# A change to a kernel

A Trainium2 kernel in raw Bass. Each change is traced through the code before it is run; then its result is given, and at the end why.

## The inputs

From the reference program:

~~~python
D_MODEL = 2048
BATCH = 1
SEQ = 256
DEPTH = 1
HEAD_DIM = 128
N_HEADS = D_MODEL // HEAD_DIM
N_FOX_HEADS = N_HEADS // 2
N_NSA_HEADS = N_HEADS - N_FOX_HEADS
NSA_GROUP = 4
NSA_KV_HEADS = N_NSA_HEADS // NSA_GROUP
D_MIX = (N_FOX_HEADS + N_NSA_HEADS) * HEAD_DIM
CMP_BLOCK = 32
CMP_STRIDE = 16
SLC_BLOCK = 64
SLC_TOPK = 16
WINDOW = 512
Q_BLOCK = 128
D_FF = -(-8 * D_MODEL // (3 * 256)) * 256
RMS_EPS = 1e-6
NEG_INF = -1e30
FORCE_SCORE = 1e9
FOX_W = N_FOX_HEADS * HEAD_DIM
NSA_W = N_NSA_HEADS * HEAD_DIM
KV_W = NSA_KV_HEADS * HEAD_DIM
IN_SPLITS = (FOX_W, FOX_W, FOX_W, N_FOX_HEADS, NSA_W, KV_W, KV_W, KV_W, KV_W, KV_W, KV_W, 3 * N_NSA_HEADS)
IN_WIDTH = sum(IN_SPLITS)
N_ATTN_HEADS = 8
ATTN_WIDTH = N_ATTN_HEADS * HEAD_DIM
N_CONV_GROUPS = 8
CONV_CH = N_CONV_GROUPS * HEAD_DIM
MIX_WIDTH = ATTN_WIDTH + CONV_CH
IN_COLS = 3 * ATTN_WIDTH + 2 * CONV_CH
CONV_K = 31
MOBA_BLOCK = 256
MOBA_TOPK = 3
Q_CHUNK = 128
N_MOD = 6
LN_EPS = 1e-5
NEG_INF_2 = -1e30
def setup_inputs(seed=0):
    out = dict(first_inputs(seed))
    for name, value in second_inputs(seed + 1).items():
        if name != "x":
            out[name + "_2"] = value
    return out
def setup_inputs(seed=0):
    import zlib
    import numpy as np
    out = dict(_drawn_inputs(seed))
    spreads = {}
    factors = {'attn_norm': 4.545,
     'fox_q_norm': 8.0,
     'fox_k_norm': 8.0,
     'nsa_q_norm': 8.0,
     'cmp_k_norm': 8.0,
     'slc_k_norm': 8.0,
     'win_k_norm': 8.0,
     'cmp_pos_k': 28.553,
     'cmp_pos_v': 7.786,
     'ffn_norm': 3.858,
     'mix_pre_g_2': 8.0,
     'mix_post_g_2': 181.127,
     'conv_b_2': 57.04,
     'conv_ln_g_2': 171.843,
     'conv_ln_b_2': 179.377,
     'ffn_pre_g_2': 182.105,
     'ffn_post_g_2': 200.0}
    for name, (base, spread) in spreads.items():
        noise = np.random.default_rng([zlib.crc32(name.encode()), seed]).standard_normal(out[name].shape)
        drawn = base * np.exp(spread * noise) if base else spread * noise
        out[name] = __import__('jax').numpy.asarray(drawn.astype(out[name].dtype))
    for name, factor in factors.items():
        out[name] = (out[name] * factor).astype(out[name].dtype)
    return out
~~~

## The kernel

This version passes the check below. Parts that the changes do not touch are left out, as marked.

~~~python
def build_two_blocks(nc, io, out):
    import concourse.bass as bass
    from concourse import mybir
    from contextlib import ExitStack
    import itertools
    F32, F32R = mybir.dt.float32, mybir.dt.float32r
    ACT = mybir.ActivationFunctionType
    ALU = mybir.AluOpType
    AX = mybir.AxisListType
    P = 128
    T, D = io["x"].shape[1], io["x"].shape[2]
    TT = T // P
    KD = D // P
    FF = io["w_gate"].shape[2]
    HD = io["fox_q_norm"].shape[1]
    FOX_H = io["fox_forget_bias"].shape[1]
    NSA_H, NSA_G = 8, 2
    HPG = NSA_H // NSA_G
# ... lines 19 to 21 left out
    NU = KD // KPU
# ... lines 23 to 26 left out
    CONV_K, CONV_CH = io["conv_w_2"].shape[1], io["conv_w_2"].shape[2]
    CONV_G = CONV_CH // P
# ... lines 29 to 38 left out
    def chunk(w, n0, st, prev=None, k0=0, nu=NU, n_step=0, ada=None, **more):
        c = dict(w=w, n0=n0, n_step=n_step, st=st, prev=prev, k0=k0, nu=nu, C=pos["C"], U=pos["U"],
                 R=pos["R"], ada=None, keep=pending.pop() if pending else None, **more)
        if ada is not None and ada["half"] == 1:
# ... lines 43 to 50 left out
    o_ff = 3 * FOX_H * HD
    o_qn = o_ff + FOX_H
    o_kv = o_qn + NSA_H * HD
    o_gt = o_kv + 6 * NSA_G * HD
    N_SMALL = FOX_H + 3 * NSA_H
# ... lines 56 to 63 left out
    for i, (n0, cons) in enumerate(IN1):
# ... lines 65 to 71 left out
    LAST1 = prev
    SMALL_OUT = 5
    assert IN1[SMALL_OUT - 1][1][0] == "value"
    ADA_AT = (1, 2, 5, 6)
# ... lines 76 to 81 stand in the diff
        b = ada_blk[0]
        ada_blk[0] += n
        count = n_col if kind == "col" else n_row
        i = count[0]
        count[0] += n
        return [dict(kind=kind, col=col, dst=dst, blk=b, row=i, half=h, step=step) for h in range(2)]
# ... lines 88 to 102 left out
    def ffn(tag, dst, ada_list, f, prev=None):
# ... lines 104 to 108 left out
        for g, n in enumerate(groups):
# ... lines 110 to 152 left out
            for p in range(2):
# ... lines 154 to 157 left out
                for h in range(2):
# ... lines 159 to 161 left out
                    how = ("copy" if dst == "y" and g == 0 else "part", None)
# ... lines 163 to 167 left out
    col_blocks = [("col", part * D + q * CW, (i * 4 + q) * 4) for i, part in enumerate((0, 1, 3, 4))
# ... lines 169 to 173 left out
    MOD_AT = next(c for c in S_FFN1 if "loop" not in c and c["ada"] and c["ada"]["row"] >= N_MOD)
# ... lines 175 to 181 left out
    CONV_DVE = [g for g in range(CONV_G) if g not in CONV_POOL]
# ... lines 183 to 190 left out
    for i, (n0, cons) in enumerate(IN2):
# ... lines 192 to 213 left out
    for s_ in S_OUT1 + S_OUT2 + S_FFN2:
        for trip in range(s_.get("loop", 1)):
            for c_ in s_.get("body", [s_]):
                a_ = c_["ada"]
                if a_ and a_["half"] == 1:
# ... lines 219 to 233 left out
    SQ_AT = {key: n + 1 for n, key in enumerate(SQUARES)}
# ... lines 235 to 252 left out
    READ, n_free = {}, [0, 0]
# ... lines 254 to 261 left out
    for h in range(FOX_H):
        JOBS.append(dict(q="fq", k="fk", v="fv", h=h, kv=h, o=h, chunk=h, first=True, last=True, gate=None,
                         table="mask", decay=True, cmp=False))
    for h in range(NSA_H):
        for b, (k, vv) in enumerate((("ks", "vs"), ("kw", "vw"))):
            JOBS.append(dict(q="nq", k=k, v=vv, h=h, kv=h // HPG, o=FOX_H + h, chunk=FOX_H + h, first=b == 0,
                             last=b == 1, gate=3 * h + 1 + b, table="alibi", decay=False, cmp=b == 1))
    N_JOB1, N_OUT_1 = len(JOBS), FOX_H + NSA_H
# ... lines 270 to 273 left out
    with top:
# ... lines 275 to 280 left out
        def filler(name, bytes_, scope=None, side=None):
            return sb(name, [P, bytes_ // 4], F32, scope, side)
        filler("fill_left", LINE - 128)
# ... lines 284 to 288 left out
        w_small = sb("w_small", [P, KD, N_SMALL], F32, begin)
        filler("begin_fill", 8192 - 4 * (2 * P + CONV_CH + KD * N_SMALL), begin)
# ... lines 291 to 293 left out
        pick = sb("pick", [64, NSA_G, P], F32, begin)
        pick_k = sb("pick_k", [64, 64], F32, begin)
        filler("mid_fill", 4 * (KD * T - 2048 - 4 * TAB - 3 * P - 64), begin)
        blocks = [sb(n, [P, CMP_BLOCK, 2, NSA_G, CMP_STRIDE], F32R, begin) for n in ("blk_k", "blk_v")]
        begin.close()
        decays = ExitStack()
        tabs = sb("tabs", [P, FOX_H, T], F32, decays)
        filler("tabs_fill", 4 * (KD * T - FOX_H * T), decays)
        cmp_cost = sb("cmp_cost", [P, TT * NSA_H, 32], F32, decays)
        cmp_prob = sb("cmp_prob", [P, TT * NSA_H, 32], F32, decays)
        decays.close()
        mid_hi = sb("mid_hi", [P, KD, T], F32R)
        mid_lo = sb("mid_lo", [P, KD, T], F32R)
        raw = sb("raw", [P, RAW_SLOTS, KPU, CW])
        w_both = sb("w_both", [P, 2, SPLIT_SLOTS, KPU, CW], F32R)
# ... lines 309 to 316 left out
        conv_w_cols = sb("conv_w_cols", [P, CONV_G, CONV_K + 1])
        q_gain = sb("q_gain", [P, 2])
        norm_scale = sb("norm_scale", [P, 4, KD])
        norm_shift = sb("norm_shift", [P, 4, KD])
        mod_cols = sb("mod_cols", [P, 4 * KD])
        c_act = sb("c_act", [P, KD])
# ... lines 323 to 331 left out
        filler("fill_small", 416 - 4 * TT * (D // CW))
        filler("fill_right", LINE - 32, side="right")
        right = ExitStack()
        act_hi = sb("act_hi", [P, KD, T], F32R, right, "right")
        act_lo = sb("act_lo", [P, KD, T], F32R, right, "right")
# ... lines 337 to 346 left out
        conv_sq = sb("conv_sq", [P, CONV_G, T], F32, right, "right")
# ... lines 348 to 350 left out
        for n_ in ("act_hold_a", "act_hold_b"):
            sb(n_, [P, KD, T], F32, right, "right")
        A = ExitStack()
        heads = {n: sb(n, [P, k, T], F32, A) for n, k in
                 (("fq", FOX_H), ("fk", FOX_H), ("nq", NSA_H), ("kc", NSA_G), ("vc", NSA_G), ("ks", NSA_G),
                  ("kw", NSA_G))}
        vals = {n: sb(n, [P, TT, k, HD], F32, A) for n, k in (("fv", FOX_H), ("vs", NSA_G), ("vw", NSA_G))}
# ... lines 358 to 362 left out
        near = sb("near", [P, FOX_H, P], F32, A1)
        A1.close()
        ws = sb("ws", [P, KD, 2, N_SMALL], F32R, A)
        small = sb("small", [P, TT, N_SMALL], F32, A)
        forget_bias = sb("forget_bias", [P, FOX_H], F32, A)
        upper = sb("upper", [P, P], F32, A)
        mask = sb("mask", [P, T], F32, A)
        alibi = sb("alibi", [P, NSA_H, T], F32, A)
        cmp_tab = sb("cmp_tab", [P, TT, NSA_H, 32], F32, A)
        cmp_ok = sb("cmp_ok", [P, TT, 32], F32, A)
        lf = sb("lf", [P, 6, TT, FOX_H], F32, A)
        gates = sb("gates", [P, TT, 3 * NSA_H], F32, A)
        gate_e = sb("gate_e", [P, TT, 3 * NSA_H], F32, A)
# ... lines 376 to 379 left out
        cmp_min = sb("cmp_min", [P, TT * NSA_H], F32, A)
        cmp_sum = sb("cmp_sum", [P, TT * NSA_H], F32, A)
# ... lines 382 to 395 left out
        uT = sb("uT", [P, CONV_G, CONV_K - 1 + T], F32, Cs)
        convT = sb("convT", [P, CONV_G, T], F32, Cs)
        conv_part, conv_mu = zsb[:, 0, 0:T], zsb[:, 0, T:2 * T]
# ... lines 399 to 419 left out
        MISC = [bank[6], bank[7]]
# ... lines 421 to 458 left out
        gate_exp, gates_ready = sem("gate_exp"), sem("gates_ready")
        cmp_scored, cmp_shift, cmp_exp, cmp_p, cmp_pT, cmp_pT_out = (
            sem("cmp_scored"), sem("cmp_shift"), sem("cmp_exp"), sem("cmp_p"), sem("cmp_pT"), sem("cmp_pT_out"))
# ... lines 462 to 464 left out
        o_hi, o_lo = sem("o_hi"), sem("o_lo")
        uT_zero, conv_prod, conv_pool, conv_dve = sem("uT_zero"), sem("conv_prod"), sem("conv_pool"), sem("conv_dve")
        ln_part, ln_mu, ln_sub, ln_add = sem("ln_part"), sem("ln_mu"), sem("ln_sub"), sem("ln_add")
# ... lines 468 to 481 left out
        ROWS0 = [(io["attn_norm"][0].rearrange("(k p) -> k p", p=P), 0, KD),
                 (io["ffn_norm"][0].rearrange("(k p) -> k p", p=P), 16, KD),
                 (io["mix_pre_g_2"][0].rearrange("(k p) -> k p", p=P), 32, KD),
                 (io["ffn_pre_g_2"][0].rearrange("(k p) -> k p", p=P), 48, KD),
                 (io["c_2"][0].rearrange("(k p) -> k p", p=P), 64, KD),
                 (io["fox_q_norm"], 80, 1), (io["fox_k_norm"], 81, 1), (io["nsa_q_norm"], 82, 1),
                 (io["cmp_k_norm"], 83, 1), (io["slc_k_norm"], 84, 1), (io["win_k_norm"], 85, 1),
                 (io["conv_b_2"][0].rearrange("(k p) -> k p", p=P), 86, CONV_G),
                 (io["conv_ln_g_2"][0].rearrange("(k p) -> k p", p=P), 94, CONV_G),
                 (io["conv_ln_b_2"][0].rearrange("(k p) -> k p", p=P), 102, CONV_G)]
# ... lines 492 to 540 left out
        def _(sp):
            sp.dma_start(rows0[0:KD, :], ROWS0[0][0]).then_inc(gain_loaded, 16)
# ... lines 543 to 561 left out
            def ada_load(c, r, i):
# ... lines 563 to 568 left out
                k = a["half"] * 8 + 2 * i
# ... lines 570 to 572 left out
                if a["half"] == 0 and i == 0:
# ... lines 574 to 611 left out
            def load_out1(c, r):
                if c is c0:
                    sp.wait_ge(scored, FOX_H)
# ... lines 615 to 644 left out
            for n, (c0, c1) in enumerate(((0, 1024), (1024, 1536), (1536, D))):
# ... lines 646 to 649 left out
        def _(pool):
            n = [0]
            def link(ins):
                n[0] += 1
                ins.then_inc(chain_p, 1)
                pool.wait_ge(chain_p, n[0])
            for i, val in enumerate((1e-6, 1e-5, 1.0, 0.0)):
# ... lines 657 to 665 left out
            dist = alibi[:, NSA_H - 1, :]
            link(pool.iota(dist, pattern=[[-1, T]], base=P, channel_multiplier=1,
                           allow_small_or_imprecise_dtypes=True))
            for h in range(NSA_H):
                slope = 2.0 ** (-8.0 * (h + 1) / NSA_H)
                link(pool.tensor_scalar(alibi[:, h, :], dist, slope, None, ALU.mult))
                link(pool.tensor_tensor(alibi[:, h, :], alibi[:, h, :], mask[:, :], ALU.add))
            pat = [[P, TT], [0, NSA_H], [-CMP_STRIDE, 32]]
# ... lines 674 to 676 left out
            for h in range(NSA_H):
                slope = 2.0 ** (-8.0 * (h + 1) / NSA_H)
# ... lines 679 to 681 left out
            link(pool.memset(cmp_ok[:, :, :], 1.0))
            link(pool.affine_select(out=cmp_ok[:, :, :], in_=cmp_ok[:, :, :], pattern=[pat[0], pat[2]],
# ... lines 684 to 690 left out
            for h in range(FOX_H):
                r0 = 32 * (h % 4)
                link(pool.partition_broadcast(tabs[:, h, :], cumT[r0:r0 + 1, h // 4, :]))
            for h in range(FOX_H):
                link(pool.tensor_tensor(near[:, h, :], mask[:, P:T], tabs[:, h, 0:P], ALU.subtract))
                pool.tensor_tensor(tabs[:, h, :], mask[:, :], tabs[:, h, :], ALU.subtract).then_inc(decay_made, 1)
# ... lines 697 to 719 left out
            for half in range(2):
                pool.wait_ge(turn_out_a, TURNS.index(("glu", half)) + 1)
                pool.wait_ge(turn_out_d, TURNS.index(("glu", half)) + 1)
                for g in [g for g in CONV_POOL if g // 4 == half]:
                    pool.tensor_scalar(convT[:, g, :], uT[:, g, 0:T], conv_w_cols[:, g, 0:1], cols[:, 86 + g:87 + g],
# ... lines 725 to 727 left out
                for n, (k, g) in enumerate(PRODUCTS):
                    if g // 4 == half:
                        pool.wait_ge(conv_prod, n + 1)
                        pool.wait_ge(conv_pool, pool_at[g])
                        pool.tensor_tensor(convT[:, g, :], convT[:, g, :], conv_tmp[:, n % N_TMP, :],
                                           ALU.add).then_inc(conv_pool, 1)
# ... lines 734 to 748 stand in the diff
        def _(pe):
            pe.wait_ge(ident_made, 5)
            pe.wait_ge(gain_loaded, 16)
            pe.transpose(MISC[0][:, 0:KD], rows0[0:KD, :], ident[0:KD, 0:KD]).then_inc(gain_turned, 1)
            def turn_params():
# ... lines 754 to 757 left out
                for g in range(CONV_G):
# ... lines 759 to 840 left out
            def small_gemm(u):
# ... lines 842 to 844 left out
                for kk in range(KPU):
# ... lines 846 to 848 left out
                    ins = pe.matmul(MISC[0][0:2 * N_SMALL, 0:T], st, act_lo[:, k, :], start=False,
                                    stop=(k == KD - 1))
# ... lines 851 to 862 left out
            def small_fold():
                pe.wait_ge(small_folded, 1)
                for t in range(TT):
                    for part in range(2):
                        ins = pe.matmul(MISC[0][:, t * N_SMALL:(t + 1) * N_SMALL],
                                        ysb[0:2 * N_SMALL, 0, t * P:(t + 1) * P],
                                        ident[0:2 * N_SMALL, part * N_SMALL:(part + 1) * N_SMALL],
                                        start=(part == 0), stop=(part == 1))
# ... lines 871 to 897 left out
            def products(c, r, u, tiles):
# ... lines 899 to 902 left out
                def part(a, w, stop=False):
# ... lines 904 to 911 left out
                if n is not None:
                    part(hi, w_hi)
                    pe.wait_ge(lo_done, U + 1)
                    part(hi, w_lo)
                    pe.wait_ge(act_lo_done, n + u + 1)
                    return part(lo, w_hi, stop=True)
# ... lines 918 to 924 left out
                return part(hi, w_lo, stop=True)
            def gemm(c, r, before=lambda u: None, after=lambda u: None, units=None):
                C, nu = c["C"], c["nu"]
                by_tile = {TAIL["C"]: SPLIT_SLOTS}.get(C, 1) if C in BY_TILE else 0
                for u in units or range(nu):
# ... lines 930 to 936 left out
                    if c.get("first") == "mix2" and u < NU - CONV_G // KPU:
                        pe.wait_ge(o_lo, N_OUT_1 + KPU * (u + 1))
                    if c.get("first") == "mix2" and u >= NU - CONV_G // KPU:
                        pe.wait_ge(ln_lo, 1 if u < NU - CONV_G // KPU // 2 else 2)
# ... lines 941 to 956 left out
                    if u == 2 and (c is MOD_AT or c is S_IN2[1]):
                        half = 0 if c is MOD_AT else 1
# ... lines 959 to 961 left out
                        pe.wait_ge(ada_cols, (half + 1) * N_MOD)
                        pe.matmul(MISC[0][:, 0:w_cols], quads[:, :], col_part[:, half * w_cols:(half + 1) * w_cols],
# ... lines 964 to 981 left out
            def attend(j0, j1, probT, hook=lambda i: None):
# ... lines 983 to 1007 left out
                for i in range(j0 + 2, j1 + 3):
                    if i < j1:
# ... lines 1010 to 1012 left out
                    if i < j1 + 2:
# ... lines 1014 to 1043 left out
            def compressed_scores(u):
# ... lines 1045 to 1050 left out
                if u == 2:
# ... lines 1052 to 1055 left out
                    for h in range(NSA_H):
                        for t in range(TT):
                            g = h // HPG
                            c0 = (t * NSA_H + h) * 32
                            ins = pe.matmul(MISC[1][:, c0:c0 + 32], heads["nq"][:, h, t * P:(t + 1) * P],
                                            kcmpT[:, 32 * g:32 * g + 32], start=True, stop=True)
                    ins.then_inc(cmp_scored, 1)
# ... lines 1063 to 1069 stand in the diff
                        for t in range(TT):
                            src = cmp_prob[:, t * NSA_H + hh * 4:t * NSA_H + hh * 4 + 4, :].rearrange(
                                "p h n -> p (h n)")
                            ins = pe.transpose(MISC[0][:, (hh * TT + t) * P:(hh * TT + t + 1) * P], src, ident[:, :])
                    ins.then_inc(cmp_pT, 1)
                if i in (N_JOB1, N_JOB1 + 1):
                    gemm(S_OUT1[0], None, units=[i - N_JOB1])
# ... lines 1077 to 1083 left out
            gemm(S_OUT1[0], None, units=range(2, NU))
# ... lines 1085 to 1090 left out
            def mean_sum(u):
                if u != NU - 2:
                    return
                pe.wait_ge(ln_part, 1)
                pe.matmul(MISC[0][:, 0:T], ones[:, :], conv_part, start=True, stop=True).then_inc(ln_sum, 1)
# ... lines 1096 to 1102 stand in the diff
            gemm(S_IN2[-1], None, after=mean_sum)
            attend(N_JOB1, len(JOBS), probT2, layer_norm)
            gemm(S_OUT2[0], None, units=range(2, NU))
            run(S_OUT2[1:], pe, gemm)
# ... lines 1107 to 1109 left out
        def _(act):
            chain = [0]
            def link(ins):
                chain[0] += 1
                ins.then_inc(chain_a, 1)
                act.wait_ge(chain_a, chain[0])
# ... lines 1116 to 1139 left out
            def first_split(c, n):
# ... lines 1141 to 1157 left out
                for u in range(2, NU):
                    if u + 1 < NU:
                        split(c, None, units=[u + 1])
# ... lines 1161 to 1168 left out
            def load_small(part):
                o, n0, n1 = ((o_ff, 0, FOX_H), (o_gt, FOX_H, N_SMALL))[part]
                act.dma_start(w_small[:, :, n0:n1], W["w_in"][:, :, o:o + n1 - n0]).then_inc(small_loaded, 16)
            def in1_split(c, r):
# ... lines 1173 to 1206 left out
                split(c, r, before, after=after)
            def out1_split(c, r):
                split(c, r, after=lambda u: tile_hi(NU + u - 4) if c is S_OUT1[3] and u >= 4 else None)
            def ffn1_split(c):
# ... lines 1211 to 1218 left out
                split(c, None, after=after)
# ... lines 1220 to 1306 left out
            def split(c, r, before=lambda u: None, units=None, after=lambda u: None):
                prods = list(c.get("products", []))
                for u in units or range(c["nu"]):
                    before(u)
                    R, U = c["R"] + u, c["U"] + u
                    if is_held(c, u):
                        act.wait_ge(held_loaded[u - (NU - HELD)], 16)
                    else:
                        act.wait_ge(raw_loaded[R % RAW_SLOTS], at(16 * (R // RAW_SLOTS + 1), r, 16 * 2 * c["nu"] // 4))
                    if U >= SPLIT_SLOTS:
                        act.wait_ge(parts_used, at(U - SPLIT_SLOTS + 1, r, 2 * c["nu"]))
                    act.activation(w_hi[:, U % SPLIT_SLOTS].rearrange("p k n -> p (k n)"),
                                   raw_of(c, u).rearrange("p k n -> p (k n)"), ACT.Copy).then_inc(hi_done, 1)
                    after(u)
                    for _ in range(-(-len(prods) // (c["nu"] - u))):
                        product(prods.pop(0))
                    if u == 3:
                        pre(c["prev"], c["C"], r)
                    if u == (3 if c is S_FFN1[0] else 5):
                        finished_squares(c["prev"], c["C"])
                    if u == 5 and c in S_OUT2[1:]:
                        wait_read(act, c["C"] - 1)
                        q = c["prev"][2]
                        for t in range(TT):
                            square(4, t, q, y_acc[:, t, q * CW:(q + 1) * CW])
                    if c is S_IN1[SMALL_OUT] and u == 6:
                        act.wait_ge(cols_ready, 2)
                        act.activation(c_act[:, :], cols[:, 64:64 + KD], ACT.Silu).then_inc(c_ready, 1)
                    if c is S_IN1[SMALL_OUT + 1] and u == 6:
                        act.wait_ge(lf_d, 1)
                        link(act.activation(lf[:, 2], lf[:, 1], ACT.Exp, scale=-1.0))
                        act.activation(lf[:, 3], lf[:, 2], ACT.Ln, bias=consts[:, 2:3]).then_inc(lf_a, 1)
                        act.activation(gate_e[:, :, :], small[:, :, FOX_H:], ACT.Exp, scale=-1.0).then_inc(gate_exp, 1)
                if u == c["nu"] - 1:
                    post(c["prev"], c["C"], r)
            def early_split(c, i, j1):
                if j1 - 3 <= i < j1 - 3 + EARLY:
                    split(c, None, units=[i - (j1 - 3)])
            def attend(j0, j1, probT, row_min, row_sum, hook=lambda i: None):
                for i in range(j0, j1 + 3):
                    if i < j1:
# ... lines 1348 to 1354 left out
                    if j0 + 2 <= i < j1 + 2:
# ... lines 1356 to 1369 left out
            run_in1(act, in1_split, lambda c: split(c, None))
            act.wait_ge(cmp_shift, 1)
            act.activation(cmp_prob[:, :, :], cmp_cost[:, :, :], ACT.Exp, scale=-1.0).then_inc(cmp_exp, 1)
            def compressed(i):
# ... lines 1374 to 1380 stand in the diff
                early_split(S_OUT1[0], i, N_JOB1)
            attend(0, N_JOB1, probT1, row_min1, row_sum1, compressed)
            split(S_OUT1[0], None, units=range(EARLY, NU))
            run(S_OUT1[1:], act, out1_split)
            ffn1_split(S_FFN1[0])
            run(S_FFN1[1:], act, split)
            root_table()
            split(S_IN2[0], None, units=range(EARLY_HEAD))
# ... lines 1389 to 1392 left out
            run(S_IN2[1:], act, split)
            def layer_norm(i):
                if i == N_JOB1 + 1:
                    act.wait_ge(parts_used, LAST_U["in2"])
                    pre(LAST2, LAST_C["in2"], None)
# ... lines 1398 to 1404 stand in the diff
                    act.activation(conv_rs[:, :], MISC[1][:, 0:T], ACT.Sqrt, bias=consts[:, 1:2],
                                   scale=1.0 / CONV_CH).then_inc(ln_std, 1)
                early_split(S_OUT2[0], i, len(JOBS))
                if i == len(JOBS) + 1:
                    conv_hi(0)
            def conv_hi(half):
                g0, g1 = half * CONV_G // 2, (half + 1) * CONV_G // 2
                act.wait_ge(ln_y, half + 1)
                for g in range(g0, g1):
                    act.activation(convT[:, g, :], convT[:, g, :], ACT.Silu, bias=cols[:, 102 + g:103 + g],
                                   scale=cols[:, 94 + g:95 + g]).then_inc(ln_silu, 1)
                act.wait_ge(ln_silu, g1)
                act.activation(mid_hi[:, CONV_G + g0:CONV_G + g1, :], convT[:, g0:g1, :], ACT.Copy).then_inc(
                    ln_hi, 1)
            attend(N_JOB1, len(JOBS), probT2, row_min2, row_sum2, layer_norm)
            split(S_OUT2[0], None, units=[EARLY])
            conv_hi(1)
            split(S_OUT2[0], None, units=range(EARLY + 1, NU))
            run(S_OUT2[1:], act, split)
            root_table()
            split(S_FFN2[0], None, units=range(EARLY_HEAD - 1))
# ... lines 1426 to 1439 left out
            split(S_FFN2[0], None, units=[EARLY_HEAD - 1])
            first_split(S_FFN2[0], 3)
            run(S_FFN2[1:], act, split)
# ... lines 1443 to 1449 left out
        def _(dve):
            chain = [0]
            def link(ins):
                chain[0] += 1
                ins.then_inc(chain_d, 1)
                dve.wait_ge(chain_d, chain[0])
# ... lines 1456 to 1460 left out
            def mean_root(i):
                dve.wait_ge(ss_act, SQ_AT[i, 0 if i == 0 else TT - 1, D // CW - 1])
                dve.tensor_reduce(mean_sq[:, i, :], sq_sum[:, i, :, :], AX.X, ALU.add).then_inc(ms_ready, 1)
                dve.wait_ge(std_ready, i + 1)
                dve.reciprocal(rstd[:, i, :], std[:, i, :]).then_inc(rstd_ready, 1)
                dve.wait_ge(rstd_ready, i + 1)
            def first_split(c, n):
# ... lines 1468 to 1483 left out
                def low(u):
# ... lines 1485 to 1487 left out
                    for cc in range(KPU):
                        k = KPU * u + cc
                        ins = dve.scalar_tensor_tensor(act_lo[:, k, :], zsb[:, i % 2, cc * T:(cc + 1) * T],
                                                       norm_shift[:, n, k:k + 1], act_hi[:, k, :].bitcast(F32),
                                                       ALU.add, ALU.subtract)
# ... lines 1493 to 1498 left out
                if n == 3:
                    gated_add(1)
                    split(c, None, units=[EARLY_HEAD - 1])
# ... lines 1502 to 1505 left out
                if n == 2:
                    split(c, None, units=[2])
                dve.wait_ge(rs_spread, n - 1)
                link(dve.tensor_copy(ysb[:, 1, T:2 * T], MISC[1][:, 0:T]))
                for u in range(2, NU):
                    scale(u)
                    if u + 1 < NU:
                        split(c, None, units=[u + 1])
# ... lines 1514 to 1518 left out
            def tile_lo(i):
                dve.wait_ge(xn_turned, i + 1)
                dve.wait_ge(act_hi_done, i + 1)
                for c in range(KPU):
                    k = KPU * (i % NU) + c
                    ins = dve.scalar_tensor_tensor(act_lo[:, k, :], TURN[i % 2][:, c * T:(c + 1) * T],
                                                   norm_scale[:, i // NU, k:k + 1], act_hi[:, k, :].bitcast(F32),
                                                   ALU.mult, ALU.subtract)
                ins.then_inc(act_lo_done, 1)
            def gather(u):
# ... lines 1529 to 1532 left out
                if 2 <= u < 6:
# ... lines 1534 to 1536 left out
                    dve.tensor_tensor(blk[:, :, 1, :], full_of(kind).rearrange("p (l m) -> p l m", l=CMP_STRIDE),
                                      blk[:, :, 0, :].bitcast(F32), ALU.subtract).then_inc(blk_lo, 1)
                    dve.wait_ge(blk_lo, u - 1)
                if u < 4:
# ... lines 1541 to 1544 left out
                    dve.tensor_tensor(
                        full_of(kind).rearrange("p (l g n) -> p l g n", l=CMP_STRIDE, g=NSA_G)[:, :, :, 0:n_b],
                        src.rearrange("p g (n l) -> p l g n", l=CMP_STRIDE),
                        pc.unsqueeze(2).unsqueeze(3).to_broadcast([P, CMP_STRIDE, NSA_G, n_b]),
# ... lines 1549 to 1554 left out
            def in1_split(c, r):
# ... lines 1556 to 1558 left out
                def after(u):
# ... lines 1560 to 1569 left out
                    if c is S_IN1[1] and u == 6:
# ... lines 1571 to 1573 left out
                        dve.tensor_copy(conv_w_cols[:, :, 0:CONV_K],
                                        MISC[1][:, 0:32 * CONV_G].rearrange("p (g k) -> p g k", k=32)[
# ... lines 1576 to 1579 left out
                        dve.tensor_copy(norm_scale[:, 1, :], cols[:, KD:2 * KD]).then_inc(cols_ready, 1)
                        dve.wait_ge(cols_ready, 3)
                    if c is S_IN1[2] and u == 2:
                        link(dve.memset(pick[:, :, :], 0.0))
                        for g in range(NSA_G):
                            n0 = CMP_STRIDE * g
                            ins = dve.tensor_tensor(
                                pick[:, g, :].rearrange("p (q n) -> p q n", n=32)[:, :, 0:CMP_STRIDE],
                                ident[0:64, n0:n0 + CMP_STRIDE].unsqueeze(1).to_broadcast([64, 4, CMP_STRIDE]),
                                ident[0:64, 32 + n0:32 + n0 + CMP_STRIDE].unsqueeze(1).to_broadcast([64, 4, CMP_STRIDE]),
# ... lines 1590 to 1603 left out
                    if c is S_IN1[-1]:
# ... lines 1605 to 1618 left out
                        if u == 6:
                            link(dve.tensor_reduce(cmp_min[:, :], cmp_cost[:, :, :], AX.X, ALU.min))
                            dve.tensor_tensor(cmp_cost[:, :, :], cmp_cost[:, :, :],
                                              cmp_min[:, :].unsqueeze(2).to_broadcast([P, TT * NSA_H, 32]),
                                              ALU.subtract).then_inc(cmp_shift, 1)
                    if c is S_IN1[2] and u == 4:
                        dve.wait_ge(ws_split_hi, 1)
                        dve.tensor_tensor(ws[:, :, 1, :], w_small[:, :, :], ws[:, :, 0, :].bitcast(F32),
                                          ALU.subtract).then_inc(ws_split, 1)
# ... lines 1628 to 1639 left out
            def pre(prev, C, r):
# ... lines 1641 to 1677 left out
                if kind in ("normed", "kv"):
# ... lines 1679 to 1681 left out
                    dve.reciprocal(head_rstd[:, :], head_std[:, :]).then_inc(head_sq, 1)
                    dve.wait_ge(head_sq, m + 1)
                    per_head = head_rstd[:, :].rearrange("p (t h) -> p t h", t=TT)
                    link(dve.tensor_tensor(per_head, per_head, rstd[:, 0, :].unsqueeze(2).to_broadcast([P, TT, HPC]),
# ... lines 1686 to 1688 left out
                    for t in range(TT):
                        ins = dve.tensor_tensor(
                            ysb[:, t, 0:k * HD].rearrange("p (h d) -> p h d", d=HD),
                            A_[t][:, 0:k * HD].rearrange("p (h d) -> p h d", d=HD),
                            head_rstd[:, t * HPC:t * HPC + k].unsqueeze(2).to_broadcast([P, k, HD]), ALU.mult)
# ... lines 1694 to 1707 left out
            def post(prev, C, r):
                if prev is None or prev[0] in ("value", "keep_a", "add", "gate"):
                    return
                if prev[0] == "up":
                    q = prev[1]
                    k0 = at(prev[2], r, 4)
                    for t in range(TT):
                        dve.wait_ge(mid_hi_done, at(2 * q + t + 1, r, 2))
                        dve.tensor_tensor(mid_lo[:, bass.ds(k0, 4), t * P:(t + 1) * P],
                                          TURN[t][:, :].rearrange("p (k t) -> p k t", t=P),
                                          mid_hi[:, bass.ds(k0, 4), t * P:(t + 1) * P].bitcast(F32),
                                          ALU.subtract).then_inc(mid_lo_done, 1)
# ... lines 1720 to 1723 left out
            def conv_step(k, g):
# ... lines 1725 to 1732 left out
                part = MISC[i // 2][:, (i % 2) * T:(i % 2 + 1) * T] if i < 4 else convT[:, g, :]
                if k == 0:
                    ins = dve.tensor_scalar(part, src, wk, cols[:, 86 + g:87 + g], ALU.mult, ALU.add)
                else:
                    o = part if k < CONV_K - 1 else convT[:, g, :]
                    ins = dve.scalar_tensor_tensor(o, src, wk, part, ALU.mult, ALU.add)
                ins.then_inc(conv_dve, 1)
                conv_n[0] += 1
            def ada_step(c, r, i):
# ... lines 1742 to 1744 left out
                for kk in range(KPU):
                    k = a["half"] * 8 + 2 * i + kk
# ... lines 1747 to 1759 left out
                if a["kind"] == "col" and a["half"] == 1 and i == 3:
# ... lines 1761 to 1764 left out
                    dve.tensor_reduce(col_part[:, bass.ds(at(w_cols * a["row"], r, w_cols), w_cols)],
                                      ada_t[:, :].rearrange("p (b i) -> p b i", i=32), AX.X, ALU.add).then_inc(
# ... lines 1767 to 1774 left out
            def mods(half):
                n = 2 * KD
                dve.wait_ge(mods_summed, half + 1)
                for q in range(4):
                    ins = dve.tensor_copy(mod_cols[32 * q:32 * q + 32, half * n:(half + 1) * n],
                                          MISC[0][32 * q:32 * q + 32, 0:4 * n].rearrange("p (n q) -> p n q", q=4)[:, :, q])
                link(ins)
                sh, sc = half * n, half * n + KD
                dve.tensor_copy(norm_shift[:, 2 + half, :], mod_cols[:, sh:sh + KD])
                link(dve.scalar_tensor_tensor(norm_scale[:, 2 + half, :], mod_cols[:, sc:sc + KD], 1.0,
                                              cols[:, (2 + half) * KD:(3 + half) * KD], ALU.add, ALU.mult))
            def split(c, r, before=lambda u: None, after=lambda u: None, units=None):
                nu = c["nu"]
                conv = list(c.get("conv", []))
                for u in units or range(nu):
# ... lines 1790 to 1794 left out
                    dve.tensor_tensor(w_lo[:, U % SPLIT_SLOTS].rearrange("p k n -> p (k n)"),
                                      raw_of(c, u).rearrange("p k n -> p (k n)"),
                                      w_hi[:, U % SPLIT_SLOTS].bitcast(F32).rearrange("p k n -> p (k n)"),
                                      ALU.subtract).then_inc(lo_done, 1)
# ... lines 1799 to 1814 left out
                    if c is S_IN1[SMALL_OUT + 1] and u == 3:
                        dve.wait_ge(small_mm, 2)
                        dve.tensor_tensor(small[:, :, :], MISC[0][:, 0:TT * N_SMALL].rearrange("p (t n) -> p t n", t=TT),
                                          rstd[:, 0, :].unsqueeze(2).to_broadcast([P, TT, N_SMALL]),
# ... lines 1819 to 1825 left out
                    if c is S_IN1[SMALL_OUT + 1] and u == 3:
                        dve.wait_ge(small_out, 1)
                        link(dve.tensor_tensor(lf[:, 0], small[:, :, 0:FOX_H],
                                               forget_bias[:, :].unsqueeze(1).to_broadcast([P, TT, FOX_H]), ALU.add))
# ... lines 1830 to 1835 left out
                    if c is S_IN1[SMALL_OUT + 2] and u == 1:
                        dve.wait_ge(lf_a, 1)
                        dve.tensor_tensor(lf[:, 5], lf[:, 3], lf[:, 4], ALU.subtract).then_inc(lf_d, 1)
# ... lines 1839 to 1844 left out
                        dve.reciprocal(gates[:, :, :], gate_e[:, :, :]).then_inc(gates_ready, 1)
                    if u == 5 and c["prev"] and c["prev"][0] == "add" and c["prev"][3] == "gated_sum":
                        gate_sum(c["prev"])
                if u < nu - 1:
                    return
                if c["ada"] and nu < 7:
# ... lines 1851 to 1858 stand in the diff
                        b = JOBS[i]
                        tab = {"mask2": lambda: mask2[:, :], "alibi": lambda: alibi[:, b["h"], :],
                               "mask": lambda: None}[b["table"]]()
                        if b["decay"]:
# ... lines 1863 to 1872 left out
                    if j0 < i <= j1:
# ... lines 1874 to 1876 left out
                        link(dve.reciprocal(row_inv[:, j % 2, :], row_sum[:, j % 2, :]))
                        if b["gate"] is not None:
                            link(dve.tensor_tensor(row_inv[:, j % 2, :], row_inv[:, j % 2, :],
                                                   gates[:, :, b["gate"]], ALU.mult))
# ... lines 1881 to 1883 left out
                    if i >= j0 + 4 and JOBS[i - 4]["last"]:
                        b = JOBS[i - 4]
                        dve.wait_ge(o_hi, b["o"] + 1)
                        dve.tensor_tensor(mid_lo[:, b["chunk"], :], bank[4 + b["o"] % 2][:, 0:T],
                                          mid_hi[:, b["chunk"], :].bitcast(F32), ALU.subtract).then_inc(o_lo, 1)
# ... lines 1889 to 1930 left out
                dve.tensor_tensor(ident[quad, quad], along[quad, :], across[quad, :], ALU.is_equal).then_inc(ident_made, 1)
            dve.wait_ge(ident_made, 5)
            dve.wait_ge(gain_turned, 1)
# ... lines 1934 to 1953 stand in the diff
            split(S_OUT1[0], None, units=range(EARLY, NU))
            run(S_OUT1[1:], dve, out1_split)
            ffn1_split(S_FFN1[0])
            run(S_FFN1[1:], dve, split)
            split(S_IN2[0], None, units=range(2))
# ... lines 1959 to 1963 left out
            run(S_IN2[1:], dve, split)
            def layer_norm(i):
                if i == len(JOBS) + 1:
                    dve.wait_ge(ln_std, 1)
                    dve.reciprocal(conv_rs[:, :], conv_rs[:, :]).then_inc(ln_d, 1)
                early_split(S_OUT2[0], i, len(JOBS))
                if i == len(JOBS) + 1:
                    dve.wait_ge(ln_d, 1)
                    for half in range(2):
                        part = convT[:, half * CONV_G // 2:(half + 1) * CONV_G // 2, :]
                        dve.tensor_tensor(part, part, conv_rs[:, :].unsqueeze(1).to_broadcast([P, CONV_G // 2, T]),
                                          ALU.mult).then_inc(ln_y, 1)
            def conv_lo(half):
                k0, k1 = half * CONV_G // 2, (half + 1) * CONV_G // 2
                dve.wait_ge(ln_hi, half + 1)
                dve.tensor_tensor(mid_lo[:, CONV_G + k0:CONV_G + k1, :], convT[:, k0:k1, :],
                                  mid_hi[:, CONV_G + k0:CONV_G + k1, :].bitcast(F32), ALU.subtract).then_inc(
# ... lines 1981 to 1983 left out
            dve.tensor_reduce(conv_part, convT[:, :, :].rearrange("p g t -> p t g"), AX.X, ALU.add).then_inc(ln_part, 1)
            dve.wait_ge(ln_sum, 1)
            dve.tensor_scalar(conv_mu, MISC[0][:, 0:T], 1.0 / CONV_CH, None, ALU.mult).then_inc(ln_mu, 1)
            attend(N_JOB1, len(JOBS), row_min2, row_sum2, row_inv2, layer_norm)
            conv_lo(0)
            split(S_OUT2[0], None, units=[EARLY])
            conv_lo(1)
            split(S_OUT2[0], None, units=range(EARLY + 1, NU))
            run(S_OUT2[1:], dve, split)
            split(S_FFN2[0], None, units=range(EARLY_HEAD - 1))
# ... lines 1994 to 1998 left out
            dve.tensor_reduce(mean_sq[:, 3, :], sq_sum[:, 3, :, :], AX.X, ALU.add).then_inc(ms_ready, 1)
            last_add(LAST_OUT2, LAST_C["out2"], 1)
            dve.wait_ge(std_ready, 4)
            dve.reciprocal(rstd[:, 3, :], std[:, 3, :]).then_inc(rstd_ready, 1)
# ... lines 2003 to 2006 left out
            link(dve.tensor_reduce(dots, x_dot_y[:, :, :], AX.X, ALU.add))
# ... lines 2008 to 2011 left out
            link(dve.tensor_reduce(own, sq_sum[:, 4, :, :], AX.X, ALU.add))
# ... lines 2013 to 2017 left out
            dve.reciprocal(rstd[:, 4, :], std[:, 4, :]).then_inc(rstd_ready, 1)
# ... lines 2019 to 2021 left out
            run(S_FFN2[1:], dve, split)
            q3 = slice(D - CW, D)
            for t in range(TT):
# ... lines 2025 to 2027 left out
                dve.tensor_reduce(mean_sq[:, 5, t:t + 1], sq_sum[:, 5, t, :], AX.X, ALU.add).then_inc(ms_end, 1)
                dve.wait_ge(std_end, t + 1)
                dve.reciprocal(rstd[:, 5, t:t + 1], std[:, 5, t:t + 1]).then_inc(rstd_end, 1)
# ... lines 2031 to 2044 left out
def kernel(**inputs):
# ... lines 2046 to 2051 left out
    for name in INPUTS:
        a = np.ascontiguousarray(inputs[name])
        arrays[f"in_{name}"] = a
        io[name] = nc.dram_tensor(f"in_{name}", a.shape, mybir.dt.from_np(a.dtype), kind="ExternalInput").ap()
# ... lines 2056 to 2060 left out
~~~

## The check

Each version is built for the chip and then run in the instruction-level simulator with its race detector on. The run must end, and the outputs must be finite and agree with the reference within bounds. A version can fail by a data race, a semaphore race, a deadlock, NaN or inf, wrong values, a read of memory that it has not written, or a refusal by the build. The simulator fills memory that was never written with NaN and refuses most reads of bytes that still belong to an earlier tile.

## Change 1, to the kernel above

~~~diff
--- before.py
+++ after.py
@@ -76,6 +76,7 @@
     ADA_LATE = (4, 5, 6, 7)
     ADA_FIRST = (2, 3, 4, 5)
     EARLY = 4
+    CMP_TURN = 7
     U_IN1 = pos["U"]
     ada_blk, n_row, n_col = [0], [0], [0]
     def ada_pair(kind, col, dst, step=0, n=1):
@@ -734,15 +735,16 @@
                         done += 1
                         pool_at[g] = done
             pool.wait_ge(ln_mu, 1)
-            for half in range(2):
-                part = convT[:, half * CONV_G // 2:(half + 1) * CONV_G // 2, :]
-                pool.tensor_tensor(part, part, conv_mu.unsqueeze(1).to_broadcast([P, CONV_G // 2, T]),
-                                   ALU.subtract).then_inc(ln_sub, 1)
+            for g in range(CONV_G):
+                pool.tensor_tensor(convT[:, g, :], convT[:, g, :], conv_mu, ALU.subtract).then_inc(ln_sub, 1)
             pool.wait_ge(ln_sq, 2)
-            for n, g in enumerate((CONV_G // 2, CONV_G // 4, CONV_G // 8)):
-                pool.tensor_tensor(conv_sq[:, 0:g, :], conv_sq[:, 0:g, :], conv_sq[:, g:2 * g, :],
-                                   ALU.add).then_inc(ln_add, 1)
-                pool.wait_ge(ln_add, n + 1)
+            added = 0
+            for half in (CONV_G // 2, CONV_G // 4, CONV_G // 8):
+                for g in range(half):
+                    pool.tensor_tensor(conv_sq[:, g, :], conv_sq[:, g, :], conv_sq[:, g + half, :],
+                                       ALU.add).then_inc(ln_add, 1)
+                added += half
+                pool.wait_ge(ln_add, added)
             for i in range(2, len(ROW_AT)):
                 sum_row(i)
         @block.tensor
@@ -1063,7 +1065,7 @@
                 if u == NU - 2:
                     first_scores(0)
             def compressed(i):
-                if i == 3:
+                if i == CMP_TURN:
                     pe.wait_ge(cmp_p, 1)
                     pe.wait_ge(vc_ready, 1)
                     for hh in range(2):
@@ -1096,7 +1098,7 @@
                 first_scores(N_JOB1)
             def layer_norm(i):
                 if i == len(JOBS):
-                    pe.wait_ge(ln_add, 3)
+                    pe.wait_ge(ln_add, CONV_G - 1)
                     pe.matmul(MISC[1][:, 0:T], ones[:, :], conv_sq[:, 0, :], start=True, stop=True).then_inc(ln_var, 1)
                 if i in (len(JOBS), len(JOBS) + 1):
                     gemm(S_OUT2[0], None, units=[i - len(JOBS)])
@@ -1374,7 +1376,7 @@
                 if i == 1:
                     act.wait_ge(parts_used, LAST_U["in1"])
                     pre(LAST1, C_IN1, None)
-                if i == 4:
+                if i == CMP_TURN + 1:
                     act.wait_ge(cmp_pT, 1)
                     act.activation(cmp_probT[:, :, :].rearrange("p h t -> p (h t)"), MISC[0][:, :],
                                    ACT.Copy).then_inc(cmp_pT_out, 1)
@@ -1398,7 +1400,7 @@
                 if i in (N_JOB1 + 2, N_JOB1 + 3):
                     half = i - N_JOB1 - 2
                     part = slice(half * CONV_G // 2, (half + 1) * CONV_G // 2)
-                    act.wait_ge(ln_sub, half + 1)
+                    act.wait_ge(ln_sub, (half + 1) * CONV_G // 2)
                     act.activation(conv_sq[:, part, :], convT[:, part, :], ACT.Square).then_inc(ln_sq, 1)
                 if i == len(JOBS):
                     act.wait_ge(ln_var, 1)
@@ -1851,8 +1853,8 @@
                     ada_step(c, r, 3)
                 post(c["prev"], c["C"], r)
             def early_split(c, i, j1):
-                if j1 - 2 <= i < j1 - 2 + EARLY:
-                    split(c, None, units=[i - (j1 - 2)])
+                if j1 - 1 <= i < j1 - 1 + EARLY:
+                    split(c, None, units=[i - (j1 - 1)])
             def attend(j0, j1, row_min, row_sum, row_inv, hook=lambda i: None):
                 for i in range(j0, j1 + 4):
                     if i < j1:
@@ -1934,20 +1936,28 @@
             dve.tensor_copy(norm_scale[:, 0, :], MISC[0][:, 0:KD]).then_inc(gain_ready, 1)
             dve.wait_ge(gain_ready, 1)
             run_in1(dve, in1_split, lambda c: split(c, None))
-            dve.wait_ge(gates_ready, 1)
-            dve.wait_ge(cmp_exp, 1)
-            probs4 = cmp_prob[:, :, :].rearrange("p (t h) n -> p t h n", t=TT)
-            link(dve.tensor_tensor(probs4, probs4, cmp_ok[:, :, :].unsqueeze(2).to_broadcast([P, TT, NSA_H, 32]),
-                                   ALU.mult))
-            link(dve.tensor_reduce(cmp_sum[:, :], cmp_prob[:, :, :], AX.X, ALU.add))
-            link(dve.tensor_scalar(cmp_sum[:, :], cmp_sum[:, :], 1e-30, None, ALU.max))
-            link(dve.reciprocal(cmp_min[:, :], cmp_sum[:, :]))
-            link(dve.tensor_tensor(cmp_min[:, :].rearrange("p (t h) -> p t h", t=TT),
-                                   cmp_min[:, :].rearrange("p (t h) -> p t h", t=TT),
-                                   gates[:, :, :].rearrange("p t (h b) -> p t h b", b=3)[:, :, :, 0], ALU.mult))
-            dve.tensor_tensor(cmp_prob[:, :, :], cmp_prob[:, :, :],
-                              cmp_min[:, :].unsqueeze(2).to_broadcast([P, TT * NSA_H, 32]), ALU.mult).then_inc(cmp_p, 1)
+            def compressed_softmax(i):
+                probs4 = cmp_prob[:, :, :].rearrange("p (t h) n -> p t h n", t=TT)
+                if i == 1:
+                    dve.wait_ge(cmp_exp, 1)
+                    link(dve.tensor_tensor(probs4, probs4,
+                                           cmp_ok[:, :, :].unsqueeze(2).to_broadcast([P, TT, NSA_H, 32]), ALU.mult))
+                if i == 2:
+                    link(dve.tensor_reduce(cmp_sum[:, :], cmp_prob[:, :, :], AX.X, ALU.add))
+                if i == 3:
+                    link(dve.tensor_scalar(cmp_sum[:, :], cmp_sum[:, :], 1e-30, None, ALU.max))
+                    link(dve.reciprocal(cmp_min[:, :], cmp_sum[:, :]))
+                if i == 4:
+                    dve.wait_ge(gates_ready, 1)
+                    link(dve.tensor_tensor(cmp_min[:, :].rearrange("p (t h) -> p t h", t=TT),
+                                           cmp_min[:, :].rearrange("p (t h) -> p t h", t=TT),
+                                           gates[:, :, :].rearrange("p t (h b) -> p t h b", b=3)[:, :, :, 0], ALU.mult))
+                if i == 5:
+                    dve.tensor_tensor(cmp_prob[:, :, :], cmp_prob[:, :, :],
+                                      cmp_min[:, :].unsqueeze(2).to_broadcast([P, TT * NSA_H, 32]),
+                                      ALU.mult).then_inc(cmp_p, 1)
             def compressed(i):
+                compressed_softmax(i)
                 early_split(S_OUT1[0], i, N_JOB1)
             attend(0, N_JOB1, row_min1, row_sum1, row_inv1, compressed)
             dve.wait_ge(c_ready, 1)
~~~

### Trace

1. The diff, in order.
 - `CMP_TURN = 7` is a new constant.
 - Pool: the mean subtraction on `convT` goes from 2 halves to one instruction per group (`ln_sub`), and the `conv_sq` tree from 3 instructions to single groups (`ln_add`).
 - PE: the transposes of `cmp_prob` into `MISC[0]` move from hook trip 3 to 7. The variance matmul waits `ln_add` at `CONV_G - 1`.
 - ACT: the copy of `MISC[0]` to `cmp_probT` moves from trip 4 to 8, and the `ln_sub` wait becomes `(half + 1) * CONV_G // 2`.
 - DVE: `early_split` starts one trip later. The compressed softmax on `cmp_prob`, `cmp_sum`, `cmp_min` is spread over hook trips 1 to 5, with `gates_ready` waited at trip 4 and `cmp_p` incremented at trip 5.

2. Pool subtraction. CONV_CH = 8 * 128, so CONV_G = 8. `ln_sub` climbs 1 to 8. ACT's half 0 waits 4 and reads groups 0 to 3; half 1 waits 8 and reads groups 4 to 7. `convT[:, g, :]` and `conv_mu` are both [128, 256] in SBUF, legal for Pool. The counts meet the groups they guard.

3. Pool tree. Half = 4: groups 0..3 add 4..7, then a wait for 4. Half = 2: groups 0, 1 add 2, 3, wait for 6. Half = 1: group 0 adds 1, wait for 7. PE waits 8 - 1 = 7. Within a level the outputs 0..half-1 and the second inputs half..2*half-1 are disjoint, so no instruction reads a neighbour's output. Every level is separated by its completion wait, which the Trainium skill's GPSIMD page asks for only across cores. Closed.

4. DVE `early_split`. With j1 = 24 (8 fox jobs plus 16 NSA jobs) the units 0..3 fall on i = 23, 24, 25, 26; the loop `range(j0, j1 + 4)` ends at 27, so all four run and `range(EARLY, NU)` continues at 4. PE's early gemm takes units 0 and 1 at i = 24 and 25, which need DVE units from trips 23 and 24. No cycle shows in the printed lines; the `raw` slot waits are left out.

5. Softmax order on DVE. Trip 1 waits `cmp_exp`, multiplies by `cmp_ok`, chained. Trip 2 reduces, chained. Trip 3 clamps and takes the reciprocal, both chained. Trip 4 waits `gates_ready` and multiplies, chained. Trip 5 scales `cmp_prob` and increments `cmp_p`. Each dependent read follows a `link`, so no stale read on DVE. First use of `gates` in `row_inv` is for job 8, later than trip 4. PE at 7 waits `cmp_p` 1, ACT at 8 waits `cmp_pT`; the first job with `cmp` true is job 9, so the copy is not obviously too late.

6. Do other writers touch the bytes of `cmp_prob` in the lengthened interval? The allocations say:
 `tabs = sb("tabs", [P, FOX_H, T], F32, decays)`, then `filler("tabs_fill", 4 * (KD * T - FOX_H * T), decays)`, then `cmp_cost`, `cmp_prob`, then `decays.close()`, then `mid_hi`, `mid_lo`.
 Bytes per partition: `tabs` 8*256*4 = 8192; the filler 4*(4096 - 2048) = 8192; together 16384. `cmp_cost` is 2*8*32*4 = 2048, at 16384..18431. `cmp_prob` is 2048, at 18432..20479. After the close `mid_hi` takes 16*256*4 = 16384, at 0..16383, and `mid_lo` begins at 16384. The body of `sb` is left out, but the filler's size makes this stacking exact.
 One chunk of `mid_lo` is 256*4 = 1024 bytes. Chunks 0 and 1 lie on `cmp_cost`; chunk 2 lies on `cmp_prob` rows 0..7 (t = 0) and chunk 3 on rows 8..15 (t = 1).

7. When does DVE write those chunks? `if i >= j0 + 4 and JOBS[i - 4]["last"]`: `dve.wait_ge(o_hi, b["o"] + 1)`, then `dve.tensor_tensor(mid_lo[:, b["chunk"], :], ...)` with `o_lo` incremented. Fox jobs have `chunk=h` and `last=True`. Trip 4 writes chunk 0, trip 5 chunk 1: only `cmp_cost`, dead after the Exp that `cmp_exp` marks. Trip 6 writes chunk 2 after `o_hi` 3, trip 7 writes chunk 3 after `o_hi` 4. A middle fox trip, 9, writes chunk 5, outside the region.

8. When does PE read them? The loop bounds fit scores of job i, transposes of job i - 2 and output matmul of job i - 3 on trip i (last trip j1 + 2 for job j1 - 1). Output of job 2 is then issued on PE trip 5 and of job 3 on trip 6; after ACT's `o_hi` DVE is free to write chunks 2 and 3. PE's reads, `src = cmp_prob[:, t * NSA_H + hh * 4:...]` for t = 0 and 1, now sit on trip 7, after both of those products. Before the change they sat on trip 3, ahead of the products whose `o_hi` releases trips 6 and 7 of DVE, and PE order plus that chain kept the reads first. The move removes this protection.

9. Could anything still hold DVE back? The printed wait for `mid_lo` is `o_hi` alone; DVE's printed lines wait on neither `cmp_pT` nor `cmp_pT_out`. Could the score dependence hold it? DVE trips 6 and 7 need scores of jobs 6 and 7, issued on PE trips 6 and 7 independently of the later reads in the hook; the exact hook position is left out, yet a scores step for job 7 ahead of the hook does not wait on the hook.
 Could PE be ordered after the writes instead? Bank `4 + o % 2` makes job 4's product on trip 7 reuse the bank of job 2, so an `o_lo` wait of 3 may order chunk 2's write before the reads, which would make the t = 0 values wrong. Chunk 3 would need `o_lo` 4, which belongs to job 5's product on trip 8. So the write of chunk 3 and the read of rows 8..15 have no order in either direction by this pipeline.

10. `MISC[0]` at trips 7 and 8: the early gemms come at trips 24 and 25, so the printed uses do not meet it. Other attention uses are left out.

11. Ranking. The Pool recount, the softmax spreading and the later split hold. The moved read of `cmp_prob` on PE against DVE's `mid_lo` writes over the same SBUF bytes is the fault: `cmp_p` orders the producer, but nothing orders the overwriting of chunk 3 against the transposes. The forecast is that the race detector reports a data race; wrong compressed attention values are the second possibility, if the waits left out order the overwrite first.

Verdict before the run: it fails with a data race (chance of passing: 5 in 100).

### Result

The version failed with a data race.

~~~text
RaceCondition: Single-core race (core 0)
WRITE(mid_lo) without proper synchronization with prior op READ(cmp_prob) which is PE instruction #1335, but this WRITE is only synchronized with PE instructions through #1328.
Prior Instruction I-4553 :  PE Matmult out=[dt.float32@bank6_set+128:[[512, 128], [1, 128]]] in=[dt.float32@ident_set:[[128, 128], [1, 128]], dt.float32@cmp_prob_set+256:[[512, 128], [1, 128]]] start_tensor_calc=True stop_tensor_calc=True is_transpose=True tile_size=(128, 128) tile_position=(0, 0) 
Current Instruction I-17460 : DVE TensorTensor wait:S[o_hi]>=4 out=[dt.float32r@mid_lo_set+768:[[4096, 128], [1, 256]]] in=[dt.float32@bank5_set:[[512, 128], [1, 256]], dt.float32@mid_hi_set+768:[[4096, 128], [1, 256]]] op=AluOpType.subtract  update:S[o_lo]++1
~~~

## Trying a fix

Steps 6 to 9 found it: `mid_lo_set+768` is chunk 3, `cmp_prob_set+256` is t = 1, and the write, which waits `S[o_hi]>=4`, is only synchronized with PE instructions through #1328, before read #1335. Reads must precede job 2's product, which frees chunk 2 too; `CMP_TURN = 4` supplies that, with `cmp_p` by trip 3.

~~~diff
--- before.py
+++ after.py
@@ -77,5 +77,5 @@
     ADA_FIRST = (2, 3, 4, 5)
     EARLY = 4
-    CMP_TURN = 7
+    CMP_TURN = 4
     U_IN1 = pos["U"]
     ada_blk, n_row, n_col = [0], [0], [0]
@@ -1948,10 +1948,10 @@
                     link(dve.tensor_scalar(cmp_sum[:, :], cmp_sum[:, :], 1e-30, None, ALU.max))
                     link(dve.reciprocal(cmp_min[:, :], cmp_sum[:, :]))
-                if i == 4:
+                if i == 3:
                     dve.wait_ge(gates_ready, 1)
                     link(dve.tensor_tensor(cmp_min[:, :].rearrange("p (t h) -> p t h", t=TT),
                                            cmp_min[:, :].rearrange("p (t h) -> p t h", t=TT),
                                            gates[:, :, :].rearrange("p t (h b) -> p t h b", b=3)[:, :, :, 0], ALU.mult))
-                if i == 5:
+                if i == 3:
                     dve.tensor_tensor(cmp_prob[:, :, :], cmp_prob[:, :, :],
                                       cmp_min[:, :].unsqueeze(2).to_broadcast([P, TT * NSA_H, 32]),
~~~

PE reads `cmp_prob` on trip 4, before job 2's product on trip 5, so `o_hi` 3 and 4 cover the reads wherever the hook stands. DVE reaches `cmp_p` on trip 3, which likely needs only scores up to job 3, so no cycle is expected. The `ACT` copy falls on trip 5. Remaining risks are the left-out waits around the hooks and a second fault in the Pool recount or the later split; both look small. Chance of passing: 85 in 100.

The patched version passed the check.

The pass confirms that PE's transposes on trip 4, with `cmp_p` on DVE trip 3, remove the reported race and end without deadlock; nothing was run on a chip. The patch cures the fault. It gives up two of the softmax's five trips and three of the four trips of PE's delay. "Reads must precede job 2's product" is too strong: a buffer placed elsewhere would also do. That DVE trip 3 needs scores only up to job 3 rested on left-out lines, and so did the placing of job 2's product on PE trip 5, after the hook of trip 4.

## Why change 1 failed

The deciding rule comes from the code's allocation and the message: after `decays.close()` the bytes of `cmp_prob` are handed out again, so each last read needs an order before the new tensor's write. `o_hi` gives that order only to PE work issued before the product it stands for. On trip 3 the transposes stood ahead of the products of jobs 2 and 3, so PE's order and `o_hi` protected them. A chip could be harmed too: the Trainium skill's architecture page says engines run in parallel and unsynced access to the same memory is a real hazard.

The trace in hindsight. The forecast before the run was right. Steps 6 to 9 decided it. Step 6 rested on the left-out body of `sb`, and step 8 inferred PE's trips from loop bounds; the message bears out the overlap and the missing order. Step 9's conclusion that chunk 3's write is ordered in neither direction agrees with the message. Its guess that an `o_lo` wait orders chunk 2's write before the t = 0 reads stays open. In the patched version the overlap remains, but the reads come before the products that release both writes.

To carry over. When a read of a buffer from a closed allocation scope moves later, compute in bytes which later tensor reuses its space, and check that the new position still precedes an event each overwriting instruction waits for, or that another wait orders the read before that write.
